# A change to a kernel

A Trainium2 kernel in Tile for eight cores. Each change is traced through the code before it is run; then its result is given, and at the end why.

## The inputs

From the reference program:

~~~python
D_MODEL = 1024
BATCH = 1
SEQ = 2048
DEPTH = 2
GRID_W = 64
CTX_LEN = 256
EPS = 1e-6
POOL_GROUPS = 4
POOL_WINDOWS = (2, 4, 8, 16)
POOL_WIDTH = D_MODEL // 4
POOL_GROUP_DIM = POOL_WIDTH // POOL_GROUPS
HEAD_DIM = 128
N_Q_HEADS = (D_MODEL - POOL_WIDTH) // HEAD_DIM
N_KV_HEADS = 2
ATT_WIDTH = N_Q_HEADS * HEAD_DIM
KV_WIDTH = N_KV_HEADS * HEAD_DIM
Q_BLOCK = 128
ROPE_THETA = 10000.0
ROPE_FREQS = HEAD_DIM // 4
EVEN_SPLITS = (POOL_WIDTH, 2 * POOL_WIDTH, 2 * POOL_WIDTH + ATT_WIDTH,
               2 * POOL_WIDTH + ATT_WIDTH + KV_WIDTH, 2 * POOL_WIDTH + ATT_WIDTH + 2 * KV_WIDTH)
EVEN_IN = 2 * POOL_WIDTH + 2 * ATT_WIDTH + 2 * KV_WIDTH
EVEN_MIX = POOL_WIDTH + ATT_WIDTH
HY_ORDER = 2
HY_WIDTH = 3 * D_MODEL // 4
HY_EMB = 33
HY_BANDS = (HY_EMB - 1) // 2
HY_HIDDEN = 64
HY_DECAY_TARGET = 1e-2
HY_FAST_DECAY = 0.3
HY_SLOW_DECAY = 1.5
FN_WIDTH = D_MODEL - HY_WIDTH
ODD_IN = (HY_ORDER + 2) * HY_WIDTH + 2 * FN_WIDTH
ODD_MIX = HY_WIDTH + FN_WIDTH
~~~

The reference program's inputs, by name, type and shape, before any split over the cores:

~~~text
x: bfloat16 [1, 2048, 1024]
c: bfloat16 [1, 1024]
ctx: bfloat16 [1, 256, 1024]
c_ctx: bfloat16 [1024]
w_mod: bfloat16 [2, 1024, 3072]
b_mod: bfloat16 [2, 3072]
norm_g: bfloat16 [2, 1024]
ev_w_in: bfloat16 [1, 1024, 2560]
ev_w_out: bfloat16 [1, 1024, 1024]
pool_w: bfloat16 [1, 4, 64, 64]
pool_scale: bfloat16 [1, 256]
q_norm_g: bfloat16 [1, 128]
k_norm_g: bfloat16 [1, 128]
od_w_in: bfloat16 [1, 1024, 3584]
od_w_out: bfloat16 [1, 1024, 1024]
hy_conv_w: bfloat16 [1, 3, 2304]
hy_conv_b: bfloat16 [1, 2304]
hy_w1: bfloat16 [1, 33, 64]
hy_b1: bfloat16 [1, 64]
hy_w2: bfloat16 [1, 64, 64]
hy_b2: bfloat16 [1, 64]
hy_w3: bfloat16 [1, 64, 3072]
hy_freq: bfloat16 [1, 64]
hy_skip: bfloat16 [1, 2, 768]
fn_w: bfloat16 [1, 256, 256]
final_g: bfloat16 [1024]
~~~

## The kernel

This version passes the check below. Parts that the changes do not touch are left out, as marked.

~~~python
import math
import numpy as np
import ml_dtypes
import concourse.bass as bass
import concourse.tile as tile
from concourse import mybir
from concourse.libnrt import PhysicalAddress
from concourse.replica_groups import get_dma_mask_from_physical, logical_to_physical_core_id
BF = mybir.dt.bfloat16
FH = mybir.dt.float16
F32 = mybir.dt.float32
ALU = mybir.AluOpType
ACTF = mybir.ActivationFunctionType
AX = mybir.AxisListType
RG = [list(range(8))]
ALLAX = ("core_a", "core_b", "hbm")
NBF = ml_dtypes.bfloat16
DBG = None
def input_shard_spec():
    return {
        "x": (None, ALLAX, None),
        "ctx": (None, ALLAX, None),
        "w_mod": (None, None, ALLAX),
        "b_mod": (None, ALLAX),
    }
# ... lines 26 to 28 left out
    row, col = t // 64, t % 64
# ... lines 30 to 78 left out
    def stage_a(na):
        a = np.arange(na)
        w = np.zeros((na, 32))
        for r in range(32):
            f1 = r if r <= 16 else r - 16
            ph = 2 * np.pi * a * f1 / 32
            w[:, r] = np.cos(ph) if r <= 16 else -np.sin(ph)
        return w
# ... lines 87 to 128 left out
def _filter_consts():
    L = 2048
# ... lines 131 to 150 left out
def _fn_cs():
    k = np.arange(256)
    th = 2 * np.pi * (np.outer(k, k) % 256) / 256
    n = 1.0 / math.sqrt(2048.0 * 256.0)
    return np.stack([np.cos(th) * n, np.sin(th) * n], 1).reshape(256, 512)
def kernel(tc, ins, outs):
    nc = tc.nc
    dbg = DBG
    def inl(name, arr, dt=NBF):
        return nc.inline_tensor(np.ascontiguousarray(np.asarray(arr).astype(dt)), name=name)
# ... lines 161 to 181 left out
    with ExitStack() as st:
# ... lines 183 to 185 left out
        wk = st.enter_context(tc.sbuf_pool(name="work", bufs=2))
        dp = st.enter_context(tc.tile_pool(name="dram", bufs=1, space=bass.MemoryType.DRAM))
        pp = st.enter_context(tc.psum_pool(name="psum", bufs=1))
        def ps(shape, dt=F32, tag="s", name="ps"):
            bufs = {"s": 5, "t": 2, "o": 1}[tag]
            return pp.tile(shape, dt, tag=tag, name=name, bufs=bufs)
        def T(shape, dt=BF, name="t", tag=None, pool=None, **kw):
            return (pool or cp).tile(shape, dt, name=name, tag=tag or name, **kw)
        def RING(shape, name, dt=BF):
            return cp.tile(shape, dt, name=name, tag="ring", bufs=4)
        def BIG(shape, name, dt=BF):
            return cp.tile(shape, dt, name=name, tag="big6", bufs=4)
        def evac(out_ap, in_ap):
            evn[0] += 1
            if evn[0] % 2:
                nc.scalar.copy(out_ap, in_ap)
            else:
                nc.vector.tensor_copy(out_ap, in_ap)
        def dump(name, ap):
            if dbg is not None and name in dbg:
                shape = list(ap.shape)
                d = nc.dram_tensor("dbg_" + name, shape, ap.dtype)
                nc.sync.dma_start(out=d[tuple(slice(None) for _ in shape)], in_=ap)
# ... lines 209 to 218 left out
        emb = wk.tile([33, 2, 2, 256], BF, name="emb", tag="sqj")
# ... lines 220 to 225 left out
        xt = T([128, 2, 1024], name="xt", tag="xt")
# ... lines 227 to 254 left out
        def rpow(out_ap, ss_ap, inv_n, post=1.0):
            p, n = ss_ap.shape
            tmp = wk.tile([128, 16], F32, name="rpt")
            nc.vector.tensor_scalar(tmp[:p, :n], ss_ap, inv_n / (post * post), 1e-6 / (post * post), op0=ALU.mult, op1=ALU.add)
            nc.gpsimd.tensor_tensor(out_ap, tmp[:p, :n], nhalf[:p, :n], op=ALU.pow)
        cth = wk.tile([128, 2, 8], F32, name="cth")
        nc.scalar.activation(cth[:], cc_raw[:], ACTF.Tanh, scale=0.5)
        cth2 = wk.tile([128, 2, 8], F32, name="cth2")
# ... lines 263 to 268 left out
        def modulate_mm(l):
            m_loc = T([2, 384], FH, name="m_loc%d" % l)
            pm = ps([2, 384], tag="t")
            for k in range(8):
                nc.tensor.matmul(pm[:], cc[:, k, :], wm[:, l, k, :], start=(k == 0), stop=False)
            nc.tensor.matmul(pm[:], ones_b[0:1, 0:2], bm[0:1, l, :], start=False, stop=True)
            nc.vector.tensor_copy(m_loc[:], pm[:])
            return m_loc
        def modulate_x(l, m_loc):
            m_all = T([2, 8, 384], FH, name="m_all%d" % l, tag=("bigB", "hkT")[l])
            m_alls[l] = m_all
            with tc.collective(replica_groups=RG, shared_outs=[m_all[:]], sems=1) as c_:
                inc = c_.remote_dma_broadcast_einops(m_all[:], m_loc[:], remote_sem=c_.sems[0], repeat="R p f -> S p R f")
                c_.wait_inc(c_.sems[0], inc, acquire=[m_all[:]])
        def mrow(l, t):
            n0 = t * 128
            return m_alls[l][0:2, n0 // 384, n0 % 384:n0 % 384 + 128]
        def modparams(l):
            pm = ps([128, 16, 2], tag="t")
            for t in range(16):
                nc.tensor.matmul(pm[:, t, :], mrow(l, t), IDH[0:2, 0:2], start=True, stop=True)
            nc.vector.tensor_copy(modp[:, l, 0, :, :], pm[:, 0:8, :])
            sc1 = wk.tile([128, 8, 2], F32, name="sc1")
            nc.vector.tensor_scalar(sc1[:], pm[:, 8:16, :], 1.0, None, op0=ALU.add)
            nc.vector.tensor_tensor(modp[:, l, 1, :, :], sc1[:], prm[:, l * 8:(l + 1) * 8].unsqueeze(2).to_broadcast([128, 8, 2]), op=ALU.mult)
        def gates(l):
            for hh in range(2):
                pm = ps([128, 512], tag="t")
                for t in range(4):
                    nc.tensor.matmul(pm[:, t * 128:(t + 1) * 128], selg[:], mrow(l, 16 + hh * 4 + t), start=True, stop=True)
                nc.scalar.copy(gateb[:, l, hh * 512:(hh + 1) * 512], pm[:])
        m_loc0 = modulate_mm(0)
        sq_junk = wk.tile([128, 1024], BF, name="sqj", tag="sqj")
# ... lines 302 to 330 left out
        IDH = T([128, 128], FH, name="IDH")
        nc.vector.tensor_copy(IDH[:], ID)
        IDF = T([128, 128], F32, name="IDF")
# ... lines 334 to 343 left out
        def u_h2a():
            fpf_ = fpf
            nc.vector.tensor_scalar(fpf_[:, 0:1], prm[:, 92:93], 1.0 / (2 * math.pi), None, op0=ALU.mult)
            nc.vector.tensor_scalar(fpf_[:, 1:3], prm[:, 93:95], fpf_[:, 0:1], None, op0=ALU.mult)
            p1 = ps([128, 256], tag="t")
            for i in range(2):
                for hl in range(2):
                    nc.tensor.matmul(p1[64 * i:64 * (i + 1), :], w1s[:], emb[:, i, hl, :], start=(hl == 0), stop=(hl == 1))
            sin_layer(h1f[:], p1[:], 1)
            nc.vector.tensor_copy(h1h[:], h1f[:])
            nc.vector.tensor_tensor(h1l[:], h1f[:], h1h[:], op=ALU.subtract)
        def u_h2b():
            p2 = ps([128, 256], tag="t")
            for i in range(2):
                sl = slice(64 * i, 64 * (i + 1))
                nc.tensor.matmul(p2[sl, :], w2s[sl, :], h1h[sl, :], start=True, stop=False)
                nc.tensor.matmul(p2[sl, :], w2s[sl, :], h1l[sl, :], start=False, stop=True)
            sin_layer(h2l[:], p2[:], 2)
        fpf = T([128, 4], F32, name="fpf")
        MAGIC = 12582912.0
        def sin_layer(out_t, pmm, bcol):
            u = wk.tile([128, 256], F32, name="fu", tag="sth")
            nc.vector.tensor_scalar(u[:], pmm, fpf[:, 0:1], fpf[:, bcol:bcol + 1], op0=ALU.mult, op1=ALU.add)
            r = wk.tile([128, 256], F32, name="fr", tag="tg")
            nc.vector.tensor_scalar(r[:], u[:], MAGIC, None, op0=ALU.add)
            nc.vector.scalar_tensor_tensor(u[:], r[:], MAGIC, u[:], op0=ALU.subtract, op1=ALU.subtract)
            nc.scalar.activation(out_t, u[:], ACTF.Sin, scale=-6.2831850)
        h1f = wk.tile([128, 256], F32, name="h1f", tag="tg")
# ... lines 372 to 405 left out
        KV = T([128, 1092], FH, name="KV", tag="KV")
# ... lines 407 to 413 left out
        for h in range(2):
# ... lines 415 to 418 left out
            kb = wk.tile([128, 288], FH, name="qb", tag="qb")
            nc.scalar.copy(kb[:], pk[:])
            sq = wk.tile([128, 288], BF, name="qsq", tag="qsq")
            nc.scalar.activation(sq[:], pk[:], ACTF.Square)
            kbs.append(kb)
            sqs.append(sq)
        def vproj(t, c0, n, out_ap, eng):
            m = 128 if t < 2 else 32
            pv = ps([128, 256], tag="t")
            for k in range(8):
                nc.tensor.matmul(pv[0:m, :], hT[:, k, t * 128:t * 128 + m], Wkv[:, k, c0:c0 + 256], start=(k == 0), stop=(k == 7))
            nc.scalar.copy(out_ap, pv[0:m, :].rearrange("p (h c) -> p h c", h=2) if len(out_ap.shape) == 3 else pv[0:m, :])
        vproj(0, 256, 256, KVv[:, 0, :, 0:128], 0)
        for h in range(2):
# ... lines 433 to 437 left out
            t1 = wk.tile([128, 288], F32, name="qt1", tag="qt1")
            nc.vector.tensor_tensor(t1[:], pks[h][:], Ct[:, 1, :], op=ALU.mult)
            t2 = wk.tile([128, 288], F32, name="qt2", tag="qt2")
# ... lines 441 to 446 left out
        hkd = [dp.tile([96, 4096], BF, name="hkd%d" % o) for o in range(2)]
        nrm = T([96, 2, 4], F32, name="nrm")
        skt = T([96, 2], F32, name="skt")
        hks = {}
# ... lines 451 to 454 left out
        def hk_mm(o, i, ch):
            if (o, i) not in hks:
                if o:
                    both = T([96, 2, 2048], name="hk1", tag="x1")
                    hks[1, 0], hks[1, 1] = both[:, 0, :], both[:, 1, :]
                else:
                    hks[o, i] = BIG([96, 2048], "hk")
            p3 = ps([96, 512], tag="t")
            nc.tensor.matmul(p3[:], w3s[64 * i:64 * (i + 1), o, :], h2a[64 * i:64 * (i + 1), ch * 2:(ch + 1) * 2, :].rearrange("p a b -> p (a b)"), start=True, stop=True)
            dst = hks[o, i][:, ch * 512:(ch + 1) * 512]
            if o and ch % 2 and not (i and ch == 3):
                hp = wk.tile([96, 512], BF, name="hp", tag="sth")
                nc.scalar.copy(hp[:], p3[:])
                nc.gpsimd.tensor_tensor(dst, hp[:], decay[:, i, ch * 512:(ch + 1) * 512], op=ALU.mult)
            else:
                nc.vector.tensor_tensor(dst, p3[:], decay[:, i, ch * 512:(ch + 1) * 512], op=ALU.mult)
        def hk_abs(o, i, c2):
            hj = wk.tile([96, 1024], BF, name="hj", tag="sqj")
            nc.scalar.activation(hj[:], hks[o, i][:, c2 * 1024:(c2 + 1) * 1024], ACTF.Abs, accum_out=nrm[:, o, i * 2 + c2:i * 2 + c2 + 1])
        hk_absu = [(o, i, c2) for o in range(2) for i in range(2) for c2 in range(2)]
        def hk_fin(o):
            nr = wk.tile([96, 4], F32, name="nr")
            nc.vector.reduce_sum(nr[:, 0:1], nrm[:, o, :], axis=AX.X)
            nc.vector.tensor_scalar(nr[:, 1:2], nr[:, 0:1], 1e-6, None, op0=ALU.add)
            nc.vector.reciprocal(nr[:, 2:3], nr[:, 1:2])
            k0 = wk.tile([96, 1], F32, name="k0")
            nc.vector.scalar_tensor_tensor(k0[:], hks[o, 0][:, 0:1], nr[:, 2:3], skt[:, o:o + 1], op0=ALU.mult, op1=ALU.add)
            for i in range(2):
                nc.vector.tensor_scalar(hks[o, i][:], hks[o, i][:], nr[:, 2:3], None, op0=ALU.mult)
            nc.vector.tensor_copy(hks[o, 0][:, 0:1], k0[:])
            nc.vector.memset(hks[o, 1][:, 0:1], 0.0)
            for i in range(2):
                sync.dma_start(out=hkd[o][:, i * 2048:(i + 1) * 2048], in_=hks[o, i][:])
        hk_units = [(o, i, ch) for o in range(2) for i in range(2) for ch in range(4)]
        vproj(1, 256, 256, KVv[:, 1, :, 0:128], 0)
        hk_mm(*hk_units[0])
        cv = T([32, 2, 129], FH, name="cv")
        nc.vector.memset(cv[:, :, 128:129], 1.0)
        vproj(2, 256, 256, cv[:, :, 0:128], 0)
        hk_mm(*hk_units[1])
        ed_in = dp.tile([48, 258], FH, name="ed_in")
        ed_out = dp.tile([8, 48, 258], FH, name="ed_out")
# ... lines 497 to 499 left out
        vproj(0, 512, 256, av[:, 0, 0:256], 0)
        hk_mm(*hk_units[2])
        hk_abs(*hk_absu[0])
        sync.dma_start(out=ed_in[32:40, :], in_=av[0:8, 0, :])
# ... lines 504 to 509 left out
        vproj(1, 512, 256, av[:, 1, 0:256], 0)
        hk_mm(*hk_units[3])
        sync.dma_start(out=ed_in[40:48, :], in_=av[120:128, 1, :])
        dump("KV", KV[:])
        dump("av", av[:])
        KVa = T([128, 8, 1092], FH, name="KVa", tag="bigB")
        gates(0)
        edv = ed_out[:, :, :].rearrange("r a b -> (r a b)")
# ... lines 518 to 527 left out
        def q_rest(h, pk, kb, sq):
            pr = ps([128, 256])
            nc.tensor.matmul(pr[:], rotg[:, 0, :], kb[:, 0:256], start=True, stop=True)
            for t in range(2):
                nc.tensor.matmul(qss[:, h * 2 + t:h * 2 + t + 1], sq[:, t * 128:(t + 1) * 128], ones_b[:, 0:1], start=True, stop=True)
            t1 = wk.tile([128, 288], F32, name="qt1", tag="qt1")
            nc.vector.tensor_tensor(t1[:, 0:256], pk[:], Ct[:, 0, 0:256], op=ALU.mult)
            t2 = wk.tile([128, 288], F32, name="qt2", tag="qt2")
            nc.vector.tensor_tensor(t2[:, 0:256], pr[:], cs[:, 1, 0:256], op=ALU.mult)
            nc.vector.tensor_tensor(qT[:, h, :], t1[:, 0:256], t2[:, 0:256], op=ALU.add)
        for h in range(6):
# ... lines 539 to 541 left out
            kb = wk.tile([128, 288], FH, name="qb", tag="qb")
            nc.scalar.copy(kb[:, 0:256], pk[:])
            sq = wk.tile([128, 288], BF, name="qsq", tag="qsq")
# ... lines 545 to 559 left out
        CV = T([128, 2, 258], FH, name="CV")
# ... lines 561 to 573 left out
        def silu2(out_ap, in_ps, n, tag):
            th = wk.tile([128, 512], F32, name="sth", tag="sth")
            nc.scalar.activation(th[:, 0:n], in_ps, ACTF.Tanh, scale=0.5)
            nc.vector.scalar_tensor_tensor(out_ap, th[:, 0:n], 1.0, in_ps, op0=ALU.add, op1=ALU.mult)
        def kslice(h, b):
            if b < 4:
                return [(i * 256, KVa[:, 2 * b + i, h * 288:h * 288 + 256]) for i in range(2)]
            return [(0, KVa[:, :, h * 288 + 256:h * 288 + 288])]
        def vtile(h, kt):
            if kt < 16:
                c0 = 576 + (kt % 2) * 258 + h * 129
                return KVa[:, kt // 2, c0:c0 + 129]
            return CV[:, kt - 16, h * 129:(h + 1) * 129]
        bg = T([128, 2, 768], name="bg", tag="bg")
        ag = T([128, 2, 256], name="ag")
        yT = T([128, 8, 256], FH, name="yT", tag="yT")
        psc = T([128, 2], F32, name="psc")
        nc.vector.tensor_scalar(psc[:], prm[:, 88:90], 0.5, None, op0=ALU.mult)
        def silu_pair(out_ap, pv_ap, n):
            th = wk.tile([128, 512], F32, name="sth", tag="sth")
            nc.scalar.activation(th[:, 0:n], pv_ap, ACTF.Tanh, scale=0.5)
            yield
            nc.vector.scalar_tensor_tensor(out_ap, th[:, 0:n], 1.0, pv_ap, op0=ALU.add, op1=ALU.mult)
        def u_bg(t, c0, c1, tag="t"):
            pv = ps([128, 512], tag=tag)
            for k in range(8):
                nc.tensor.matmul(pv[:, 0:c1 - c0], hT[:, k, t * 128:(t + 1) * 128], Wb[:, k, c0:c1], start=(k == 0), stop=(k == 7))
            yield
            yield from silu_pair(bg[:, t, c0:c1], pv[:, 0:c1 - c0], c1 - c0)
        def u_ag(g):
            pv = ps([128, 256], tag="t")
            for k in range(8):
                nc.tensor.matmul(pv[:], wap[:, k * 256 + g * 128:k * 256 + (g + 1) * 128], hT[:, k, 0:256], start=(k == 0), stop=(k == 7))
            yield
            yield from silu_pair(ag[:, g, :], pv[:], 256)
        def u_pool(cg):
            pd = ps([128, 256], tag="t")
            for gi in range(2):
                g = cg * 2 + gi
                for t in range(3):
                    lh = av[:, t, g * 64:(g + 1) * 64] if t < 2 else halo[:, g * 64:(g + 1) * 64]
                    nc.tensor.matmul(pd[gi * 64:(gi + 1) * 64, :], lh, plb[:, g, t, :], start=(t == 0), stop=(t == 2))
            yield
            dT = wk.tile([128, 256], FH, name="dT", tag="qb")
            nc.scalar.copy(dT[:], pd[:])
            yield
            py = ps([128, 256], tag="t")
            nc.tensor.matmul(py[:], pw[:, cg, :], dT[:], start=True, stop=True)
            nc.vector.scalar_tensor_tensor(yT[:, cg, :], py[:], psc[:, cg:cg + 1], ag[:, cg, :], op0=ALU.mult, op1=ALU.mult)
        def u_gate(l, hh):
            pm = ps([128, 512], tag="t")
            for t in range(4):
                nc.tensor.matmul(pm[:, t * 128:(t + 1) * 128], selg[:], mrow(l, 16 + hh * 4 + t), start=True, stop=True)
            yield
            nc.scalar.activation(gateb[:, l, hh * 512:(hh + 1) * 512], pm[:], ACTF.Copy, scale=0.5)
        def u_modp(l):
            yield
            yield
            modparams(l)
        def drain(g):
            for _ in g:
                pass
        pre = [u_bg(t, c0, c1, "s") for t in range(2) for (c0, c1) in ((0, 512), (512, 768))]
        for n_, g in enumerate(pre):
            next(g)
            hk_mm(*hk_units[10 + n_])
            next(g)
            next(g, None)
            if n_ in (1, 3):
                hk_abs(*hk_absu[4 + n_ // 2])
            if n_ == 0:
                hk_fin(0)
        FM = T([128, 2, 512], name="FM")
        def u_fm(ko):
            pf = ps([128, 512], tag="t")
            for half in range(2):
                for k in range(2):
                    nc.tensor.matmul(pf[:, half * 256:(half + 1) * 256], fcs[:, k, half * 256 + ko * 128:half * 256 + (ko + 1) * 128], fw[:, k, :], start=(k == 0), stop=(k == 1))
            yield
            nc.scalar.copy(FM[:, ko, :], pf[:])
        w1v = ins["od_w_in"][0, :, :].rearrange("(k p) n -> p k n", p=128)
        W1 = {}
        def ldw1(nm, c0, c1):
            W1[nm] = RING([128, 8, c1 - c0], "W1" + nm)
            nc.sync.dma_start(out=W1[nm][:], in_=w1v[:, :, c0:c1])
        hkT = {}
        def ld_hkT(o):
            hkT[o] = T([128, 24, 128], name="hkT", tag="hkT")
            sync.dma_start(out=hkT[o][:], in_=hkd[o][:, :].rearrange("(q c) (a b) -> (c a) q b", c=4, b=128))
        M = ps([128, 512], tag="o")
        yball = T([128, 2, 6, 128], FH, name="yball")
        def att_mm(h, q, b):
            sb = ps([128, 512] if b < 4 else [128, 256])
            for (o, kap) in kslice(h // 3, b):
                nc.tensor.matmul(sb[:, o:o + 256], qT[:, h, q * 128:(q + 1) * 128], kap, start=True, stop=True)
            return sb
        class Step:
            pass
        def att_max(s_, b):
            n = 512 if b < 4 else 256
            nc.vector.reduce_max(s_.mx5[:, b:b + 1], s_.S[b][:, 0:n], axis=AX.X)
        def att_bias(s_):
            hq = s_.h * 2 + s_.q
            s_.mx = wk.tile([128, 8], F32, name="mx")
            nc.vector.tensor_scalar(s_.mx[:, 0:5], s_.mx5[:, 0:5], nrq[:, hq:hq + 1], 3.0e38, op0=ALU.mult, op1=ALU.min, accum_out=s_.mx[:, 5:6])
        def att_exp(s_, b):
            hq = s_.h * 2 + s_.q
            if b == 0:
                s_.P = BIG([128, 2304], "P", FH)
            n = 512 if b < 4 else 256
            nc.scalar.activation(s_.P[:, b * 512:b * 512 + n], s_.S[b][:, 0:n], ACTF.Exp, bias=s_.mx[:, 5:6], scale=rq[:, hq:hq + 1])
        def new_step(h, q):
            s_ = Step()
            s_.h, s_.q, s_.S = h, q, {}
            s_.mx5 = wk.tile([128, 8], F32, name="mx5")
            return s_
        def att_T(s_, g3):
            if g3 == 0:
                s_.PT = BIG([128, 18, 128], "PT", FH)
            pt = ps([128, 6, 128], FH, tag="t")
            for i in range(6):
                kt = g3 * 6 + i
                nc.tensor.transpose(pt[:, i, :], s_.P[:, kt * 128:(kt + 1) * 128], IDH[:])
            return pt
        def att_pv(s_, c):
            if s_ is not None:
                if c == 0:
                    s_.po = M[:, (s_.h % 2) * 256:(s_.h % 2) * 256 + 129]
                for kt in range(c * 6, c * 6 + 6):
                    nc.tensor.matmul(s_.po[:, 0:129], s_.PT[:, kt, :], vtile(s_.h // 3, kt), start=(kt == 0), stop=(kt == 17))
        def att_recip(s_):
            s_.li = wk.tile([128, 1], F32, name="li")
            nc.vector.reciprocal(s_.li[:], s_.po[:, 128:129])
        def att_norm(s_):
            nc.vector.scalar_tensor_tensor(yball[:, s_.q, s_.h, :], s_.po[:, 0:128], s_.li[:], bg[:, s_.q, s_.h * 128:(s_.h + 1) * 128], op0=ALU.mult, op1=ALU.mult)
        def att_yT(q, h0, h1):
            pt = ps([128, h1 - h0, 128], FH, tag="t")
            for h in range(h0, h1):
                nc.tensor.transpose(pt[:, h - h0, :], yball[:, q, h, :], IDH[:])
            nc.vector.tensor_scalar(yT[:, 2 + h0:2 + h1, q * 128:(q + 1) * 128], pt[:], 0.5, None, op0=ALU.mult)
        def u_yT(q, h0, h1):
            att_yT(q, h0, h1)
            yield
        def u_wo(q, hh, n2):
            c0 = hh * 512 + n2 * 256
            pw_ = ps([128, 256], tag="t")
            for k in range(8):
                nc.tensor.matmul(pw_[:], yT[:, k, q * 128:(q + 1) * 128], wo0[hh][:, k, n2 * 256:(n2 + 1) * 256], start=(k == 0), stop=(k == 7))
            nc.vector.tensor_tensor(x1[:, q, c0:c0 + 256], pw_[:], xt[:, q, c0:c0 + 256], op=ALU.add)
            yield
        steps = [(h, q) for q in range(2) for h in range(6)]
        def u_hk(*us):
            for u_ in us:
                hk_mm(*u_)
            yield
        def u_hkabs(n_):
            yield
            hk_abs(*hk_absu[n_])
            yield
        def u_hkfin():
            yield
            yield
            hk_fin(1)
        fill = {0: [u_hk(hk_units[14]), u_hkabs(6)], 1: [u_hk(hk_units[15])], 2: [u_ag(0), u_hkabs(7)], 3: [u_ag(1), u_hkfin()], 4: [u_pool(0), u_modp(1)], 5: [u_pool(1), u_fm(0)], 6: [u_gate(1, 0), u_fm(1)], 7: [u_yT(0, 0, 6), u_gate(1, 1)],
                8: [u_wo(0, 0, 0)], 9: [u_wo(0, 0, 1)], 10: [u_wo(0, 1, 0)], 11: [u_yT(1, 0, 4), u_wo(0, 1, 1)]}
        cur = new_step(*steps[0])
        for b in range(5):
            cur.S[b] = att_mm(cur.h, cur.q, b)
            att_max(cur, b)
        nc.vector.tensor_scalar(nrq[:], rq[:], -1.0, None, op0=ALU.mult)
        att_bias(cur)
        ml1 = modulate_mm(1)
        modulate_x(1, ml1)
        prev = None
        nxt = new_step(*steps[1])
        x1 = None
        wap = RING([128, 5120], "wap")
        sync.dma_start(out=wap[:, 0:2048].rearrange("p (k n) -> p k n", k=8), in_=w0v[:, :, 256:512])
        plb = wap[:, 2048:5120].rearrange("p (a b c) -> p a b c", a=4, b=3)
        sync.dma_start(out=wap[:, 2048:5120], in_=d_pool[bass.ds(pid, 1), :, :].rearrange("o p f -> (o p) f"))
        FB = T([128, 17, 3, 128], name="FB")
        sync.dma_start(out=FB[:].rearrange("p a b c -> p (a b c)"), in_=d_fb[:, :])
        wov = ins["ev_w_out"][0, :, :].rearrange("(k p) n -> p k n", p=128)
        wo0 = []
        for hh in range(2):
            w_ = RING([128, 8, 512], "wo0")
            sync.dma_start(out=w_[:], in_=wov[:, :, hh * 512:(hh + 1) * 512])
            wo0.append(w_)
        fcs = T([128, 2, 512], name="fcs", tag="cxt")
        sync.dma_start(out=fcs[:], in_=d_fcs[:, :].rearrange("(k p) n -> p k n", p=128))
        fw = T([128, 2, 256], name="fw", tag="uF")
        sync.dma_start(out=fw[:], in_=ins["fn_w"][0, :, :].rearrange("(k p) n -> p k n", p=128))
        for i_ in range(len(steps)):
            fl = fill.get(i_, [])
            if i_ == 0:
                ldw1("v", 0, 768)
            if i_ == 2:
                for hh in range(2):
                    nc.gpsimd.tensor_tensor(wo0[hh][:], wo0[hh][:], gateb[:, 0, hh * 512:(hh + 1) * 512].unsqueeze(1).to_broadcast([128, 8, 512]), op=ALU.mult)
            if i_ == 4:
                ldw1("f", 3072, 3584)
            if i_ == 7:
                x1 = T([128, 2, 1024], F32, name="x1")
            if i_ == 8:
                ld_hkT(0)
            def phase(fl):
                for f in fl:
                    next(f, None)
            if i_ == 0:
                phase(fl)
            def smm(b):
                if nxt:
                    nxt.S[b] = att_mm(nxt.h, nxt.q, b)
            def smax(b):
                if nxt:
                    att_max(nxt, b)
            att_exp(cur, 0)
            smm(0)
            smax(0)
            att_pv(prev, 2)
            phase(fl)
            att_exp(cur, 1)
            smm(1)
            smax(1)
            p0 = att_T(cur, 0)
            phase(fl)
            att_exp(cur, 2)
            smm(2)
            smax(2)
            p1 = att_T(cur, 1)
            att_exp(cur, 3)
            smm(3)
            smax(3)
            att_exp(cur, 4)
            smm(4)
            smax(4)
            if nxt:
                att_bias(nxt)
            nc.scalar.copy(cur.PT[:, 0:6, :], p0[:])
            nc.scalar.copy(cur.PT[:, 6:12, :], p1[:])
            p2 = att_T(cur, 2)
            if prev is not None:
                att_recip(prev)
            nc.vector.tensor_copy(cur.PT[:, 12:18, :], p2[:])
            if prev is not None:
                att_norm(prev)
            att_pv(cur, 0)
            att_pv(cur, 1)
            phase(fill.get(i_ + 1, []))
            prev = cur
            cur = nxt
            nxt = new_step(*steps[i_ + 2]) if i_ + 2 < len(steps) else None
        Kf = T([128, 17, 2, 192], name="Kf", tag="Kf")
        Yk = {}
        def kf_a(o, g4, eng):
            if g4 == 0:
                Yk[o] = BIG([128, 32, 96], "Yk")
            py = ps([128, 4, 4, 32], tag="t")
            for i in range(4):
                nc.tensor.matmul(py[:, i, :, :].rearrange("p c r -> p (c r)"), hkT[o][:, g4 * 4 + i, :], FA32, start=True, stop=True)
            eng(Yk[o][:, :, g4 * 16:(g4 + 1) * 16].rearrange("p r c -> p c r"), py[:].rearrange("p q c r -> p (q c) r"))
        def kf_b(o, i, eng):
            fs = [f for f in (i * 2, i * 2 + 1) if f < 17]
            pz = ps([128, 2, 2, 96], tag="t")
            for n_, f1 in enumerate(fs):
                dftb(nc, pz[:, n_, :, :], Yk[o], FB, f1)
            eng(Kf[:, fs[0]:fs[0] + len(fs), :, o * 96:(o + 1) * 96], pz[:, 0:len(fs)])
        ss1 = T([128, 4], F32, name="ss1")
        rs1 = T([128, 2], F32, name="rs1")
        xn1 = T([128, 2, 1024], FH, name="xn1", tag="bigB")
        hT1 = T([128, 8, 258], FH, name="hT1", tag="hT")
        def sq1(q, hh):
            sqj = wk.tile([128, 512], BF, name="sqj1", tag="sqj")
            nc.scalar.activation(sqj[:], x1[:, q, hh * 512:(hh + 1) * 512], ACTF.Square, scale=1.0 / 32, accum_out=ss1[:, q * 2 + hh:q * 2 + hh + 1])
        def rms1(q):
            tmp = wk.tile([128, 1], F32, name="rmt")
            nc.vector.tensor_scalar(tmp[:], ss1[:, q * 2:q * 2 + 1], ss1[:, q * 2 + 1:q * 2 + 2], 1e-6, op0=ALU.add, op1=ALU.add)
            nc.gpsimd.tensor_tensor(rs1[:, q:q + 1], tmp[:], nhalf[:, 0:1], op=ALU.pow)
        def norm1(q):
            nc.vector.tensor_scalar(xn1[:, q, 0:512], x1[:, q, 0:512], rs1[:, q:q + 1], None, op0=ALU.mult)
            nc.scalar.activation(xn1[:, q, 512:1024], x1[:, q, 512:1024], ACTF.Copy, scale=rs1[:, q:q + 1])
        def tr1(q):
            pt = [ps([128, 4, 128], FH) for _ in range(2)]
            for k in range(8):
                nc.tensor.transpose(pt[k % 2][:, k // 2, :], xn1[:, q, k * 128:(k + 1) * 128], IDH[:])
            return pt
        def ev1(q, pt):
            for k in range(8):
                dst = hT1[:, k, 1 + q * 128:129 + q * 128]
                if k % 2:
                    nc.scalar.activation(dst, pt[1][:, k // 2, :], ACTF.Identity, bias=modp[:, 1, 0, k, 0:1], scale=modp[:, 1, 1, k, 0:1])
                else:
                    nc.vector.tensor_scalar(dst, pt[0][:, k // 2, :], modp[:, 1, 1, k, 0:1], modp[:, 1, 0, k, 0:1], op0=ALU.mult, op1=ALU.add)
        def wo_q1(hh):
            pw_ = ps([128, 512])
            for k in range(8):
                nc.tensor.matmul(pw_[:], yT[:, k, 128:256], wo0[hh][:, k, :], start=(k == 0), stop=(k == 7))
            return pw_
        att_pv(prev, 2)
        att_recip(prev)
        att_norm(prev)
        sq1(0, 0)
        sq1(0, 1)
        kf_a(0, 0, nc.scalar.copy)
        kf_a(0, 1, nc.scalar.copy)
        att_yT(1, 4, 6)
        dump("yT", yT[:])
        rms1(0)
        norm1(0)
        for hh in range(2):
            pw_ = wo_q1(hh)
            if hh == 0:
                pt0 = tr1(0)
            nc.vector.tensor_tensor(x1[:, 1, hh * 512:(hh + 1) * 512], pw_[:], xt[:, 1, hh * 512:(hh + 1) * 512], op=ALU.add)
            sq1(1, hh)
            if hh == 0:
                ev1(0, pt0)
        rms1(1)
        kf_a(0, 2, nc.vector.tensor_copy)
        kf_a(0, 3, nc.scalar.copy)
        dump("x1", x1[:])
        norm1(1)
        Ee = T([8, 2, 1024], FH, name="Ee", tag="yT")
        with tc.collective(replica_groups=RG, shared_outs=[Ee[:]], sems=1) as c_:
            i1 = c_.remote_dma_broadcast_einops(Ee[:, 0, :], xn1[0:1, 0, :], remote_sem=c_.sems[0], repeat="R p d -> S (R p) d")
            i2 = c_.remote_dma_broadcast_einops(Ee[:, 1, :], xn1[127:128, 1, :], remote_sem=c_.sems[0], repeat="R p d -> S (R p) d")
            c_.wait_inc(c_.sems[0], i1 + i2, acquire=[Ee[:]])
        for nm, c0 in (("x1", 768), ("x2", 1536)):
            W1[nm] = RING([128, 8, 768], "W1" + nm)
            nc.gpsimd.memset(W1[nm][0:1, 0, 0:1], 0.0)
            sync.dma_start(out=W1[nm][:], in_=w1v[:, :, c0:c0 + 768])
        kf_a(0, 4, nc.vector.tensor_copy)
        pt1 = tr1(1)
        ev1(1, pt1)
        kf_a(0, 5, nc.vector.tensor_copy)
        ld_hkT(1)
        def proj(nm, col, lo, hi):
            p_ = ps([128, 258])
            for k in range(8):
                nc.tensor.matmul(p_[:, 0:hi - lo], W1[nm][:, k, col:col + 128], hT1[:, k, lo:hi], start=(k == 0), stop=(k == 7))
            return p_
        Fd = dp.tile([64, 2048], BF, name="Fd")
        def a2a(src, nj, dst):
            dview = dst[:, :].rearrange("(j i) t -> j i t", i=16)
            with tc.collective(replica_groups=RG, shared_outs=[dview], sems=1) as c_:
                i1 = c_.remote_dma_broadcast_einops(dview, src, remote_sem=c_.sems[0], rearrange="R (S i) j t -> S j i (R t)", sizes={"S": 8, "i": 16, "R": 8})
                c_.wait_inc(c_.sems[0], i1, acquire=[dview])
        def conv_blk(U, g, j):
            p_ = proj(("v", "x1", "x2")[g], j * 128, 0, 258)
            jj = g * 6 + j
            t1 = wk.tile([128, 256], F32, name="cv1", tag="qt1")
            nc.scalar.activation(t1[:], p_[:, 1:257], ACTF.Identity, bias=prm[:, 70 + jj:71 + jj], scale=prm[:, 34 + jj:35 + jj])
            t2 = wk.tile([128, 256], F32, name="cv2", tag="qt2")
            nc.vector.scalar_tensor_tensor(t2[:], p_[:, 0:256], prm[:, 16 + jj:17 + jj], t1[:], op0=ALU.mult, op1=ALU.add)
            nc.vector.scalar_tensor_tensor(U[:, j, :], p_[:, 2:258], prm[:, 52 + jj:53 + jj], t2[:], op0=ALU.mult, op1=ALU.add)
        def conv_x(U, g, release=()):
            D = dp.tile([96, 2048], BF, name="D%d" % g)
# ... lines 931 to 936 left out
            Z = T([128, 12, 128], name="Z%d" % g, tag=("cs", "Ct", "kk_t")[g])
            def load(eng):
                eng.dma_start(out=Z[:], in_=D[:, :].rearrange("(q c) (a b) -> (c a) q b", c=8, b=128))
# ... lines 940 to 945 left out
        PQ = T([128, 4, 256], name="PQ", tag="KV")
        def gblk(j):
            p_ = proj("g", j * 128, 1, 257) if j < 6 else proj("f", 256 + (j - 6) * 128, 1, 257)
            silu2(gt[:, j, :], p_[:, 0:256], 256, "g1")
# ... lines 950 to 964 left out
        e1 = wk.tile([128, 8, 2], F32, name="e1")
        nc.vector.tensor_tensor(e1[:], pe[:], modp[:, 1, 1, :, 0:1].to_broadcast([128, 8, 2]), op=ALU.mult)
        e2 = wk.tile([128, 8, 2], F32, name="e2")
# ... lines 968 to 974 left out
        IB = T([128, 17, 3, 128], name="IB", tag="bigB")
        sync.dma_start(out=IB[:].rearrange("p a b c -> p (a b c)"), in_=d_ib[:, :])
        W1["g"] = RING([128, 8, 768], "W1g")
        GB = RING([128, 16, 3, 128], "GB")
# ... lines 979 to 989 left out
        def conv_a(Y, z, g2, eng):
            py = ps([128, 2, 8, 32])
            for i in range(2):
                nc.tensor.matmul(py[:, i, :, :].rearrange("p c r -> p (c r)"), z[:, g2 * 2 + i, :], FA16, start=True, stop=True)
            engs[eng](Y[:, :, g2 * 16:(g2 + 1) * 16].rearrange("p r c -> p c r"), py[:].rearrange("p q c r -> p (q c) r"))
        Us.append(T([128, 6, 256], name="U2", tag="qT"))
        Y = BIG([128, 32, 96], "Y")
# ... lines 997 to 1003 left out
        for hh in range(2):
            sync.dma_start(out=wo1[hh][:], in_=ins["od_w_out"][0, :, :].rearrange("(k p) n -> p k n", p=128)[:, :, hh * 512:(hh + 1) * 512])
        ld_x2(sync)
        YF = BIG([128, 16, 64], "YF")
        OF = BIG([32, 128, 16], "OF")
# ... lines 1009 to 1011 left out
        def four_a(g4):
            py = ps([128, 4, 8, 16])
            for i in range(4):
                nc.tensor.matmul(py[:, i, :, :].rearrange("p c r -> p (c r)"), Fin[:, g4 * 4 + i, :], FG, start=True, stop=True)
            nc.scalar.copy(YF[:, :, g4 * 32:(g4 + 1) * 32].rearrange("p r c -> p c r"), py[:].rearrange("p q c r -> p (q c) r"))
# ... lines 1017 to 1033 left out
        def conv_b(Y, i):
            fs = pairs[i]
            pz = ps([128, 2, 2, 96])
            for n_, f1 in enumerate(fs):
                dftb(nc, pz[:, n_, :, :], Y, FB, f1)
            zb = cw[:, i % 4]
            nc.scalar.copy(zb[:, 0:len(fs)], pz[:, 0:len(fs)])
            return zb
        def conv_mul(o, i, zb, between):
            fs = pairs[i]
            nf = len(fs)
            Ko = Kf[:, fs[0]:fs[0] + nf, :, o * 96:(o + 1) * 96]
            A = wk.tile([128, 2, 2, 96], BF, name="pA", tag="qsq")
            nc.vector.tensor_tensor(A[:, 0:nf], zb[:, 0:nf, 0:1, :].to_broadcast([128, nf, 2, 96]), Ko, op=ALU.mult)
            Pp = between() if between else None
            B = wk.tile([128, 2, 2, 96], BF, name="pB", tag="qt1")
            nc.vector.tensor_tensor(B[:, 0:nf], zb[:, 0:nf, 1:2, :].to_broadcast([128, nf, 2, 96]), Ko, op=ALU.mult)
            return (A, B), Pp
        def conv_add(o, i, AB):
            A, B = AB
            nf = len(pairs[i])
            Pp = cw[:, 4 + i % 4]
            nc.vector.tensor_tensor(Pp[:, 0:nf, 0, :], A[:, 0:nf, 0, :], B[:, 0:nf, 1, :], op=ALU.subtract)
            nc.gpsimd.tensor_tensor(Pp[:, 0:nf, 1, :], A[:, 0:nf, 1, :], B[:, 0:nf, 0, :], op=ALU.add)
            return Pp
        def conv_c(Pp, i):
            fs = pairs[i]
            pu = ps([128, 2, 2, 96])
            for n_, f1 in enumerate(fs):
                nc.tensor.matmul(pu[:, n_, 0, :], IB[:, f1, 0, :], Pp[:, n_, 0, :], start=True, stop=False)
                nc.tensor.matmul(pu[:, n_, 0, :], IB[:, f1, 2, :], Pp[:, n_, 1, :], start=False, stop=True)
                if 1 <= f1 <= 15:
                    nc.tensor.matmul(pu[:, n_, 1, :], IB[:, f1, 0, :], Pp[:, n_, 1, :], start=True, stop=False)
                    nc.tensor.matmul(pu[:, n_, 1, :], IB[:, f1, 1, :], Pp[:, n_, 0, :], start=False, stop=True)
            return pu
        def conv_u(U, pu, i):
            fs = pairs[i]
            f0, nf = fs[0], len(fs)
            if 1 <= i <= 7:
                nc.scalar.copy(U[:].rearrange("p c (h r) -> p r h c", h=2)[:, f0:f0 + nf], pu[:, 0:nf])
            else:
                nc.scalar.copy(U[:, :, f0:f0 + nf].rearrange("p c r -> p r c"), pu[:, 0:nf, 0, :])
                if i == 0:
                    nc.scalar.copy(U[:, :, 17], pu[:, 1, 1, :])
        fall1a = RING([128, 4, 1024], "fall1a")
        def scale_wo1(hh):
            nc.gpsimd.tensor_tensor(wo1[hh][:], wo1[hh][:], gateb[:, 1, hh * 512:(hh + 1) * 512].unsqueeze(1).to_broadcast([128, 8, 512]), op=ALU.mult)
        four = [lambda f4=f4: four_b(f4) for f4 in range(4)]
        zn1 = T([128, 12, 128], name="zn1", tag="cs")
        for o in range(2):
            U = BIG([128, 96, 32], "Uu")
# ... lines 1085 to 1107 left out
            UT = BIG([128, 24, 128], "UT")
            def trU(g8):
                for hf in range(2):
                    pt = ps([128, 4, 128], BF, tag="ts"[hf])
                    for i in range(4):
                        q = g8 * 8 + hf * 4 + i
                        nc.tensor.transpose(pt[:, i, :], U[:, q * 4:(q + 1) * 4, :].rearrange("p c r -> p (c r)"), ID)
                    (nc.vector.tensor_copy, nc.scalar.copy)[hf](UT[:, g8 * 8 + hf * 4:g8 * 8 + hf * 4 + 4, :], pt[:])
# ... lines 1116 to 1119 left out
            if o == 0:
                Y = BIG([128, 32, 96], "Y")
# ... lines 1122 to 1160 left out
        def wo1_mm(q, hh, ks):
            if (q, hh) not in pws:
                pws[q, hh] = ps([128, 512])
            for k in ks:
                nc.tensor.matmul(pws[q, hh][:], yT1[:, k, q * 128:(q + 1) * 128], wo1[hh][:, k, :], start=(k == 6), stop=(k == 5))
        for hh in range(2):
# ... lines 1167 to 1178 left out
        def x2_half(q, hh):
            sl = slice(hh * 512, (hh + 1) * 512)
            nc.vector.tensor_tensor(x2s[q][:, sl], pws[q, hh][:], x1[:, q, sl], op=ALU.add)
            sqj = wk.tile([128, 512], BF, name="sqj2", tag="sqj")
            nc.scalar.activation(sqj[:], x2s[q][:, sl], ACTF.Square, scale=1.0 / 32, accum_out=ss2[:, q * 2 + hh:q * 2 + hh + 1])
        def xg_half(q, hh):
            sl = slice(hh * 512, (hh + 1) * 512)
            nc.vector.tensor_tensor(xgs[q][:, sl], x2s[q][:, sl], fgb[:, sl], op=ALU.mult)
        def rms(q):
            tmp = wk.tile([128, 1], F32, name="rmt")
            nc.vector.tensor_scalar(tmp[:], ss2[:, q * 2:q * 2 + 1], ss2[:, q * 2 + 1:q * 2 + 2], 1e-6, op0=ALU.add, op1=ALU.add)
            nc.gpsimd.tensor_tensor(rs2[:, q:q + 1], tmp[:], nhalf[:, 0:1], op=ALU.pow)
        def fin_norm(q):
            nc.vector.tensor_scalar(fins[q][:, 0:512], xgs[q][:, 0:512], rs2[:, q:q + 1], None, op0=ALU.mult)
            nc.scalar.activation(fins[q][:, 512:1024], xgs[q][:, 512:1024], ACTF.Copy, scale=rs2[:, q:q + 1])
# ... lines 1194 to 1235 left out
def dftb(nc, pz, Y, FB, f1):
    has_im = 1 <= f1 <= 15
    nc.tensor.matmul(pz[:, 0, :], FB[:, f1, 0, :], Y[:, f1, :], start=True, stop=not has_im)
    if has_im:
        nc.tensor.matmul(pz[:, 0, :], FB[:, f1, 1, :], Y[:, 16 + f1, :], start=False, stop=True)
        nc.tensor.matmul(pz[:, 1, :], FB[:, f1, 0, :], Y[:, 16 + f1, :], start=True, stop=False)
    nc.tensor.matmul(pz[:, 1, :], FB[:, f1, 2, :], Y[:, f1, :], start=not has_im, stop=True)
~~~

## The check

Each version is built for the chip and then run in the instruction-level simulator with its race detector on. The run must end, and the outputs must be finite and agree with the reference within bounds. A version can fail by a data race, a semaphore race, a deadlock, NaN or inf, wrong values, a read of memory that it has not written, or a refusal by the build. The simulator fills memory that was never written with NaN and refuses most reads of bytes that still belong to an earlier tile. Tile gives a tile its slot at its first write; tiles of one tag take their slots in the order in which the code first writes them, while other ready work may be reordered; a deadlock over slots is found when the kernel is built. The race detector takes semaphore waits and drains, with what follows from them, as order. Queue order serves between TensorE's matmuls and transposes, except in the row-tile case below; on another engine it does not order a compute instruction's write after an earlier compute instruction's read, whatever the distance. It also counts as data races, when nothing orders them, two engines on one PSUM bank and 32-partition quadrant, reads included; two matmuls from different row tiles of one tiling mode into one bank and quadrant; and two Pool instructions in which different Q7 cores both read or both write the same 16 partitions, the cores being counted from each operand's start partition. A wait on an engine's compute instruction covers its earlier compute instructions. Most reads of SBUF or PSUM bytes last written under another tensor's name are refused, padding included.

## Change 1, to the kernel above

~~~diff
--- before.py
+++ after.py
@@ -480,9 +480,9 @@
             k0 = wk.tile([96, 1], F32, name="k0")
             nc.vector.scalar_tensor_tensor(k0[:], hks[o, 0][:, 0:1], nr[:, 2:3], skt[:, o:o + 1], op0=ALU.mult, op1=ALU.add)
             for i in range(2):
-                nc.vector.tensor_scalar(hks[o, i][:], hks[o, i][:], nr[:, 2:3], None, op0=ALU.mult)
-            nc.vector.tensor_copy(hks[o, 0][:, 0:1], k0[:])
-            nc.vector.memset(hks[o, 1][:, 0:1], 0.0)
+                (nc.gpsimd if o else nc.vector).tensor_scalar(hks[o, i][:], hks[o, i][:], nr[:, 2:3], None, op0=ALU.mult)
+            (nc.gpsimd if o else nc.vector).tensor_copy(hks[o, 0][:, 0:1], k0[:])
+            (nc.gpsimd if o else nc.vector).memset(hks[o, 1][:, 0:1], 0.0)
             for i in range(2):
                 sync.dma_start(out=hkd[o][:, i * 2048:(i + 1) * 2048], in_=hks[o, i][:])
         hk_units = [(o, i, ch) for o in range(2) for i in range(2) for ch in range(4)]
@@ -606,7 +606,8 @@
                 nc.tensor.matmul(pv[:], wap[:, k * 256 + g * 128:k * 256 + (g + 1) * 128], hT[:, k, 0:256], start=(k == 0), stop=(k == 7))
             yield
             yield from silu_pair(ag[:, g, :], pv[:], 256)
-        def u_pool(cg):
+        dTs = {}
+        def u_pool_a(cg):
             pd = ps([128, 256], tag="t")
             for gi in range(2):
                 g = cg * 2 + gi
@@ -616,10 +617,13 @@
             yield
             dT = wk.tile([128, 256], FH, name="dT", tag="qb")
             nc.scalar.copy(dT[:], pd[:])
-            yield
+            dTs[cg] = dT
+        def u_pool_b(cg):
+            dT = dTs[cg]
             py = ps([128, 256], tag="t")
             nc.tensor.matmul(py[:], pw[:, cg, :], dT[:], start=True, stop=True)
             nc.vector.scalar_tensor_tensor(yT[:, cg, :], py[:], psc[:, cg:cg + 1], ag[:, cg, :], op0=ALU.mult, op1=ALU.mult)
+            yield
         def u_gate(l, hh):
             pm = ps([128, 512], tag="t")
             for t in range(4):
@@ -627,9 +631,8 @@
             yield
             nc.scalar.activation(gateb[:, l, hh * 512:(hh + 1) * 512], pm[:], ACTF.Copy, scale=0.5)
         def u_modp(l):
-            yield
-            yield
             modparams(l)
+            yield
         def drain(g):
             for _ in g:
                 pass
@@ -698,7 +701,7 @@
         def att_pv(s_, c):
             if s_ is not None:
                 if c == 0:
-                    s_.po = M[:, (s_.h % 2) * 256:(s_.h % 2) * 256 + 129]
+                    s_.po = M
                 for kt in range(c * 6, c * 6 + 6):
                     nc.tensor.matmul(s_.po[:, 0:129], s_.PT[:, kt, :], vtile(s_.h // 3, kt), start=(kt == 0), stop=(kt == 17))
         def att_recip(s_):
@@ -731,11 +734,11 @@
             hk_abs(*hk_absu[n_])
             yield
         def u_hkfin():
-            yield
-            yield
             hk_fin(1)
-        fill = {0: [u_hk(hk_units[14]), u_hkabs(6)], 1: [u_hk(hk_units[15])], 2: [u_ag(0), u_hkabs(7)], 3: [u_ag(1), u_hkfin()], 4: [u_pool(0), u_modp(1)], 5: [u_pool(1), u_fm(0)], 6: [u_gate(1, 0), u_fm(1)], 7: [u_yT(0, 0, 6), u_gate(1, 1)],
-                8: [u_wo(0, 0, 0)], 9: [u_wo(0, 0, 1)], 10: [u_wo(0, 1, 0)], 11: [u_yT(1, 0, 4), u_wo(0, 1, 1)]}
+            yield
+        fill = {0: [u_hk(hk_units[14])], 1: [u_hk(hk_units[15]), u_hkabs(6)], 2: [u_ag(0)], 3: [u_ag(1), u_hkabs(7)], 4: [u_hkfin(), u_pool_a(0)],
+                5: [u_pool_b(0), u_pool_a(1)], 6: [u_pool_b(1), u_modp(1)], 7: [u_yT(0, 0, 6), u_wo(0, 0, 0)], 8: [u_wo(0, 0, 1), u_gate(1, 0)],
+                9: [u_wo(0, 1, 0), u_gate(1, 1)], 10: [u_wo(0, 1, 1)], 11: [u_yT(1, 0, 4)]}
         cur = new_step(*steps[0])
         for b in range(5):
             cur.S[b] = att_mm(cur.h, cur.q, b)
@@ -772,9 +775,9 @@
                     nc.gpsimd.tensor_tensor(wo0[hh][:], wo0[hh][:], gateb[:, 0, hh * 512:(hh + 1) * 512].unsqueeze(1).to_broadcast([128, 8, 512]), op=ALU.mult)
             if i_ == 4:
                 ldw1("f", 3072, 3584)
-            if i_ == 7:
+            if i_ == 6:
                 x1 = T([128, 2, 1024], F32, name="x1")
-            if i_ == 8:
+            if i_ == 10:
                 ld_hkT(0)
             def phase(fl):
                 for f in fl:
@@ -787,10 +790,12 @@
             def smax(b):
                 if nxt:
                     att_max(nxt, b)
+            if nxt is None:
+                break
             att_exp(cur, 0)
             smm(0)
             smax(0)
-            att_pv(prev, 2)
+            att_pv(prev, 0)
             phase(fl)
             att_exp(cur, 1)
             smm(1)
@@ -800,15 +805,16 @@
             att_exp(cur, 2)
             smm(2)
             smax(2)
-            p1 = att_T(cur, 1)
+            att_pv(prev, 1)
             att_exp(cur, 3)
             smm(3)
             smax(3)
+            p1 = att_T(cur, 1)
             att_exp(cur, 4)
             smm(4)
             smax(4)
-            if nxt:
-                att_bias(nxt)
+            att_bias(nxt)
+            att_pv(prev, 2)
             nc.scalar.copy(cur.PT[:, 0:6, :], p0[:])
             nc.scalar.copy(cur.PT[:, 6:12, :], p1[:])
             p2 = att_T(cur, 2)
@@ -817,8 +823,6 @@
             nc.vector.tensor_copy(cur.PT[:, 12:18, :], p2[:])
             if prev is not None:
                 att_norm(prev)
-            att_pv(cur, 0)
-            att_pv(cur, 1)
             phase(fill.get(i_ + 1, []))
             prev = cur
             cur = nxt
@@ -838,16 +842,19 @@
             for n_, f1 in enumerate(fs):
                 dftb(nc, pz[:, n_, :, :], Yk[o], FB, f1)
             eng(Kf[:, fs[0]:fs[0] + len(fs), :, o * 96:(o + 1) * 96], pz[:, 0:len(fs)])
-        ss1 = T([128, 4], F32, name="ss1")
+        ss1 = T([128, 6], F32, name="ss1")
         rs1 = T([128, 2], F32, name="rs1")
         xn1 = T([128, 2, 1024], FH, name="xn1", tag="bigB")
         hT1 = T([128, 8, 258], FH, name="hT1", tag="hT")
-        def sq1(q, hh):
+        def sq1(q, c0, c1, col):
             sqj = wk.tile([128, 512], BF, name="sqj1", tag="sqj")
-            nc.scalar.activation(sqj[:], x1[:, q, hh * 512:(hh + 1) * 512], ACTF.Square, scale=1.0 / 32, accum_out=ss1[:, q * 2 + hh:q * 2 + hh + 1])
-        def rms1(q):
+            nc.scalar.activation(sqj[:, 0:c1 - c0], x1[:, q, c0:c1], ACTF.Square, scale=1.0 / 32, accum_out=ss1[:, col:col + 1])
+        def sq1_v(q, c0, c1, col):
+            sqj = wk.tile([128, 512], BF, name="sqj1", tag="sqj")
+            nc.vector.scalar_tensor_tensor(sqj[:, 0:c1 - c0], x1[:, q, c0:c1], 1.0 / 1024, x1[:, q, c0:c1], op0=ALU.mult, op1=ALU.mult, accum_out=ss1[:, col:col + 1])
+        def rms1(q, a_, b_, eps):
             tmp = wk.tile([128, 1], F32, name="rmt")
-            nc.vector.tensor_scalar(tmp[:], ss1[:, q * 2:q * 2 + 1], ss1[:, q * 2 + 1:q * 2 + 2], 1e-6, op0=ALU.add, op1=ALU.add)
+            nc.vector.tensor_scalar(tmp[:], ss1[:, a_:a_ + 1], ss1[:, b_:b_ + 1], eps, op0=ALU.add, op1=ALU.add)
             nc.gpsimd.tensor_tensor(rs1[:, q:q + 1], tmp[:], nhalf[:, 0:1], op=ALU.pow)
         def norm1(q):
             nc.vector.tensor_scalar(xn1[:, q, 0:512], x1[:, q, 0:512], rs1[:, q:q + 1], None, op0=ALU.mult)
@@ -864,35 +871,65 @@
                     nc.scalar.activation(dst, pt[1][:, k // 2, :], ACTF.Identity, bias=modp[:, 1, 0, k, 0:1], scale=modp[:, 1, 1, k, 0:1])
                 else:
                     nc.vector.tensor_scalar(dst, pt[0][:, k // 2, :], modp[:, 1, 1, k, 0:1], modp[:, 1, 0, k, 0:1], op0=ALU.mult, op1=ALU.add)
-        def wo_q1(hh):
-            pw_ = ps([128, 512])
-            for k in range(8):
-                nc.tensor.matmul(pw_[:], yT[:, k, 128:256], wo0[hh][:, k, :], start=(k == 0), stop=(k == 7))
-            return pw_
+        pwq = [None, None]
+        def wo_q1(hh, k0, k1, c0=0, c1=512):
+            if pwq[hh] is None:
+                pwq[hh] = ps([128, 512])
+            for k in range(k0, k1):
+                nc.tensor.matmul(pwq[hh][:, c0:c1], yT[:, k, 128:256], wo0[hh][:, k, c0:c1], start=(k == 0), stop=(k == 7))
+        def x1_q1(hh, c0, c1):
+            nc.vector.tensor_tensor(x1[:, 1, hh * 512 + c0:hh * 512 + c1], pwq[hh][:, c0:c1], xt[:, 1, hh * 512 + c0:hh * 512 + c1], op=ALU.add)
+        att_exp(cur, 0)
+        att_exp(cur, 1)
+        att_exp(cur, 2)
+        att_exp(cur, 3)
+        att_exp(cur, 4)
+        sq1_v(0, 0, 512, 0)
+        sq1_v(0, 512, 1024, 1)
+        rms1(0, 0, 1, 1e-6)
+        att_pv(prev, 0)
+        att_pv(prev, 1)
+        p0 = att_T(cur, 0)
+        nc.vector.tensor_copy(cur.PT[:, 0:6, :], p0[:])
         att_pv(prev, 2)
+        p1 = att_T(cur, 1)
         att_recip(prev)
+        nc.vector.tensor_copy(cur.PT[:, 6:12, :], p1[:])
         att_norm(prev)
-        sq1(0, 0)
-        sq1(0, 1)
+        nc.vector.tensor_scalar(xn1[:, 0, 0:512], x1[:, 0, 0:512], rs1[:, 0:1], None, op0=ALU.mult)
+        nc.scalar.activation(xn1[:, 0, 512:1024], x1[:, 0, 512:1024], ACTF.Copy, scale=rs1[:, 0:1])
+        wo_q1(0, 0, 6)
+        p2 = att_T(cur, 2)
+        nc.vector.tensor_copy(cur.PT[:, 12:18, :], p2[:])
+        for c in range(3):
+            att_pv(cur, c)
+        att_yT(1, 4, 5)
+        att_recip(cur)
+        att_norm(cur)
+        wo_q1(1, 0, 6)
+        att_yT(1, 5, 6)
+        pt0 = tr1(0)
+        wo_q1(0, 6, 8)
+        x1_q1(0, 0, 512)
+        wo_q1(1, 6, 8, 0, 256)
+        x1_q1(1, 0, 256)
+        wo_q1(1, 6, 8, 256, 512)
+        x1_q1(1, 256, 512)
+        sq1(1, 0, 512, 2)
+        sq1(1, 512, 768, 3)
+        sq1(1, 768, 1024, 4)
+        nc.vector.tensor_scalar(ss1[:, 5:6], ss1[:, 2:3], ss1[:, 3:4], 1e-6, op0=ALU.add, op1=ALU.add)
+        rms1(1, 4, 5, 0.0)
+        dump("yT", yT[:])
+        ev1(0, pt0)
         kf_a(0, 0, nc.scalar.copy)
-        kf_a(0, 1, nc.scalar.copy)
-        att_yT(1, 4, 6)
-        dump("yT", yT[:])
-        rms1(0)
-        norm1(0)
-        for hh in range(2):
-            pw_ = wo_q1(hh)
-            if hh == 0:
-                pt0 = tr1(0)
-            nc.vector.tensor_tensor(x1[:, 1, hh * 512:(hh + 1) * 512], pw_[:], xt[:, 1, hh * 512:(hh + 1) * 512], op=ALU.add)
-            sq1(1, hh)
-            if hh == 0:
-                ev1(0, pt0)
-        rms1(1)
+        kf_a(0, 1, nc.vector.tensor_copy)
+        dump("x1", x1[:])
+        norm1(1)
+        drain(u_fm(0))
+        drain(u_fm(1))
         kf_a(0, 2, nc.vector.tensor_copy)
         kf_a(0, 3, nc.scalar.copy)
-        dump("x1", x1[:])
-        norm1(1)
         Ee = T([8, 2, 1024], FH, name="Ee", tag="yT")
         with tc.collective(replica_groups=RG, shared_outs=[Ee[:]], sems=1) as c_:
             i1 = c_.remote_dma_broadcast_einops(Ee[:, 0, :], xn1[0:1, 0, :], remote_sem=c_.sems[0], repeat="R p d -> S (R p) d")
~~~

### Trace

1. Hunks in order.
- `hk_fin`: for o=1 the scale, copy and memset move to Pool (`hks[1, i]`, tag "x1").
- `u_pool` splits into `_a` and `_b`, joined by `dTs` (tag "qb"). `u_modp` and `u_hkfin` now act on their first `next`.
- `s_.po` becomes all of `M` (tag "o", one bank).
- `fill` is rearranged. `x1` moves to trip 6 and `ld_hkT(0)` to trip 10.
- The loop breaks when `nxt` is None. All three `att_pv` calls run one step later, and `p1` moves after `smax(3)`.
- `ss1` grows to 6 columns. `sq1`, `rms1` and `wo_q1` take ranges; `sq1_v` and `x1_q1` are new.
- The tail is rewritten around step 11. `u_fm` is drained there.

2. Trips. At the end of trip i=10 `nxt` becomes None, since 12 < 12 is false. Trip 11 therefore breaks with cur=(5,1), prev=(4,1). Its five scores and `mx` were made in trip 10 by `smm`, `smax` and `att_bias(nxt)`. `fill[11]` gets one `next`, at the end of trip 10, and `u_yT` does all its work there. Entries 1 to 10 get three `next` calls each.

3. Generators under those calls.
- `u_hkabs(7)` reads columns 1024:2048 of (1,1), from units 14 and 15, which run in trip 0. The abs runs in trip 3, and `hk_fin(1)` follows at the end of trip 3.
- `dTs[0]` is set in trip 4's first phase. `u_pool_b(0)` reads it at the end of trip 4. `dTs[1]` is set in trip 5 and read at its end.
- `ag` is finished in trips 2 and 3, before `u_pool_b`.
- At the end of trip 6, `att_norm` of (5,0) precedes `u_yT(0,0,6)`, which precedes `u_wo(0,0,0)`. `x1` exists since the top of trip 6.
- `u_yT(1,0,4)` follows the norm of (3,1) in trip 10.

Every reader has a writer traced ahead of it.

4. Shared tags "x1" and "hkT". `hk1` is last read by the DMA in `hk_fin(1)` at the end of trip 3, and `x1` is first written at the end of trip 6. `m_all1` is last read by `u_gate(1, 1)` at the end of trip 8, and `ld_hkT(0)` is in trip 10. Both orders are sound.

5. Is the Pool work legal? The operands are bf16 SBUF tiles with an fp32 `[96,1]` scalar, and no PSUM. All three kinds of instruction start at partition 0, so each core stays on its own 16 partitions. The Vector-made `nr` and `k0` are tile reads that Tile orders with semaphores.

6. `M`. Each step accumulates in columns 0:129 with `start=(kt == 0)`. The next step's first matmul is traced after `att_norm(prev)` reads the bank. Tile records that write-after-read, so the loss of the alternating halves is safe.

7. PSUM tag "t", two slots. Within a trip the order is p0, p1, p2, then any fill tiles; in trip 0 `u_hk(hk_units[14])` also takes a tile before p0. The longest holder is `u_ag`: `pv` is taken at the end of trip i-1 and released by the last call, after p0. p1 then takes that slot, and p2 takes p0's after `nc.scalar.copy(cur.PT[:, 0:6, :], p0[:])`. `u_gate` holds until the first phase, before p0. `u_pool_a` does likewise. No tile waits for work that needs a later one.

8. Tag "s", five slots. In the tail the five `att_exp` calls free the S tiles. Then come `pwq[0]`, `pwq[1]` and the two tiles of `tr1`: four in all.

9. Tag "big6", four slots. P_i, PT_i alternate. PT_i needs the slot of PT_{i-2}, whose `att_pv` calls run in trip i-1. P_i needs that of P_{i-2}, finished by its third `att_T`. In the tail PT10, P11, PT11 and `Yk[0]` fit four.

10. Transposes against exps. p0 reads P columns 0:768 (b 0,1), p1 reads 768:1536 (b 1,2), p2 reads 1536:2304 (b 3,4). Each comes after its exps, also in the tail.

11. Tag "bigB": `KVa` and `xn1` share it. The new lines write `xn1[:, 0, 0:512]` before `att_pv(cur, c)`, which reads `KVa` through `vtile`. Is there a cycle? With one slot (the pool's default is in left-out lines), the `xn1` write waits for `KVa`'s release, thus for `att_pv(cur, 2)`. That needs the PT copies, the p2 transposes, and `att_norm(prev)` off `M`. The p2 copy is a Vector instruction written after the `xn1` write. A queue frozen in code order would lock there. But slots are given by a scheduler that lets other ready work move ahead, and first writes of one tag keep code order. The p2 copy needs "t" and an already placed PT, and neither derives from `xn1`. `wo_q1(0, 0, 6)` does not either; `tr1(0)` does, and comes after the last `KVa` reader. So the write is delayed and the graph has no cycle.

12. The split accumulation in `pwq[1]`. `k=0` covers 0:512 with start; k=6,7 then run on 0:256, a Vector read follows, then k=6,7 on 256:512. Per the Trainium skill's PSUM page, matmuls without `first_mm` add where bits are set, and a synchronised read mid-group is allowed. No second start touches that bank. The read of 0:256 and the write of 256:512 share a bank, and Tile serialises two engines there.

13. Head data for `wo_q1`. k 0..5 are pool rows and heads 0..3. `att_yT(1, 4, 5)` follows the norm of (4,1), and `att_yT(1, 5, 6)` follows that of (5,1); k 6 and 7 come after both.

14. Sums of squares. Row half 0: columns 0 and 1, scale 1/1024 against (1/32)² earlier. Half 1: columns 2, 3, 4, then column 5 = c2+c3+1e-6, and `rms1(1, 4, 5, 0.0)` adds column 4. These are equal to the old formula. Is `accum_out` of `scalar_tensor_tensor` a sum? In `att_bias`, `tensor_scalar` folds with its `op1` (min). If this op folded with mult, rs1 would be wrong. The Trainium skill does not say; a sum is the evident intent, and this remains a residual doubt.

15. `u_fm` drained late. `fcs` and `fw` are loaded before the loop, and nothing printed writes "cxt" or "uF" in between. `FM` is complete before the later projections.

16. Weighing. The riskiest new access is the `xn1` write into `KVa`'s slot, closed by step 11 because `att_pv(cur, c)` depends on nothing made from `xn1`. Next is the accumulator of step 14. No printed line gives a definite fault, so a pass is forecast, with a build-time deadlock as the main alternative.

Verdict before the run: it passes the check (chance of passing: 71 in 100).

### Result

The version deadlocked.

~~~text
concourse.bass_interp.DeadlockException: Deadlock detected!
Tile xn1_1799 (needed by I-1853, InstActivation from kernel.py::900) is waiting for a slot of tag 'bigB' of pool 'const' (bufs=1); all of that tag's slots are held by KVa_491.
If the tiles on a line above must be live at the same time, raise bufs= for their tag or give some of them another tag.
Core 0, ins I-1868, InstTensorCopy from kernel.py::903 deadlocked waiting for instruction I-1852, InstTensorScalarPtr from kernel.py::899 to start in instruction I-1868
Core 0, ins I-1881, InstMatmult from kernel.py::706 deadlocked waiting for instruction I-1868, InstTensorCopy from kernel.py::903 to complete in instruction I-1881
Core 0, ins I-1882, InstMatmult from kernel.py::706 deadlocked waiting for instruction I-1868, InstTensorCopy from kernel.py::903 to complete in instruction I-1882
Core 0, ins I-1882, InstMatmult from kernel.py::706 deadlocked waiting for instruction I-1881, InstMatmult from kernel.py::706 to start in instruction I-1882
Core 0, ins I-1883, InstMatmult from kernel.py::706 deadlocked waiting for instruction I-1882, InstMatmult from kernel.py::706 to start in instruction I-1883
Core 0, ins I-1885, InstMatmult from kernel.py::706 deadlocked waiting for instruction 
~~~

## Why change 1 failed

Another version passed the same check. Against the failing version:

~~~diff
--- before.py
+++ after.py
@@ -844,7 +844,6 @@
             eng(Kf[:, fs[0]:fs[0] + len(fs), :, o * 96:(o + 1) * 96], pz[:, 0:len(fs)])
         ss1 = T([128, 6], F32, name="ss1")
         rs1 = T([128, 2], F32, name="rs1")
-        xn1 = T([128, 2, 1024], FH, name="xn1", tag="bigB")
         hT1 = T([128, 8, 258], FH, name="hT1", tag="hT")
         def sq1(q, c0, c1, col):
             sqj = wk.tile([128, 512], BF, name="sqj1", tag="sqj")
@@ -896,6 +895,7 @@
         att_recip(prev)
         nc.vector.tensor_copy(cur.PT[:, 6:12, :], p1[:])
         att_norm(prev)
+        xn1 = BIG([128, 2, 1024], "xn1", FH)
         nc.vector.tensor_scalar(xn1[:, 0, 0:512], x1[:, 0, 0:512], rs1[:, 0:1], None, op0=ALU.mult)
         nc.scalar.activation(xn1[:, 0, 512:1024], x1[:, 0, 512:1024], ACTF.Copy, scale=rs1[:, 0:1])
         wo_q1(0, 0, 6)
@@ -911,9 +911,8 @@
         pt0 = tr1(0)
         wo_q1(0, 6, 8)
         x1_q1(0, 0, 512)
-        wo_q1(1, 6, 8, 0, 256)
+        wo_q1(1, 6, 8)
         x1_q1(1, 0, 256)
-        wo_q1(1, 6, 8, 256, 512)
         x1_q1(1, 256, 512)
         sq1(1, 0, 512, 2)
         sq1(1, 512, 768, 3)
~~~

The slot of `xn1` is the cause. The failing version keeps `xn1 = T([128, 2, 1024], FH, name="xn1", tag="bigB")` and moves its first writes ahead of the last attention step: `nc.vector.tensor_scalar(xn1[:, 0, 0:512], ...)` and the `nc.scalar.activation(xn1[:, 0, 512:1024], ...)` now precede `att_pv(cur, c)`.

The message gives "bigB" bufs=1, held by `KVa`. `KVa` is free only after its last readers, the `vtile` operands of `att_pv(cur, c)`. Those for c=2 (likely I-1881 onward) wait for I-1868, the copy into `cur.PT[:, 12:18, :]`. That copy waits for I-1852 to start; I-1852 is the Vector write of `xn1`, which needs the slot. The message names I-1853, the Scalar write of the same tile, as the instruction for which the slot is missing. This closes the cycle.

The deciding rule comes from the message: the later Vector copy waited for the earlier Vector instruction, whose tile had no slot. The first-write slot rule is in the check's text.

The kernel before the change used the same tag safely because `norm1(0)` came after the final `att_pv(prev, 2)`, the last `KVa` reader.

The repair's `xn1 = BIG([128, 2, 1024], "xn1", FH)` and removal of the old line cure it: by count the four "big6" slots hold the last two P and PT pairs, and `xn1` takes that of the older P, whose transposes are done. Rejoining `wo_q1(1, 6, 8)` does not touch the cycle.

On a chip. The build stops while the instructions are being ordered, so no program exists and nothing reaches a chip.

The trace in hindsight. Step 11 found the right tag, tiles and cycle, then closed it wrongly: "So the write is delayed and the graph has no cycle." It assumed that the Vector copy of `p2` would be moved ahead of the `xn1` write. Permission for ready work to be reordered was taken as a promise. The step itself wrote "A queue frozen in code order would lock there"; the message shows that order held, I-1868 waiting for I-1852.

The printed lines showed the danger: the `xn1` write stands before `nc.vector.tensor_copy(cur.PT[:, 12:18, :], p2[:])` on the same engine, and `vtile` reads `KVa` after it. The slot count left open there is bufs=1 in the message.

Step 14's doubt about `accum_out` played no part in this failure: the passing version keeps `sq1_v`, and its values agreed in the simulator. Step 12's split matmul is gone from the passing version; whether it would have passed was not run. Step 16 rests on step 11's false close, so its "No printed line gives a definite fault" is wrong too, though it did rank the deadlock as the alternative. Step 1's "All three `att_pv` calls run one step later" overstates the change: only the calls for c=0 and c=1 move to the next trip, where `att_pv(prev, 2)` already stood; nothing in the failure turns on it. The counts in steps 2, 7, 8 and 9 hold on recount.

To carry over. When a change moves a tile's first write ahead of the last readers of the tile that holds its only slot, check whether an instruction those readers need stands behind that write on the same engine; if so, and if that engine's queue is frozen in code order, count on a deadlock and not on the scheduler moving it ahead.
